# A change to a kernel

A Trainium2 kernel in Tile for eight cores. Each change is traced through the code before it is run; then its result is given, and at the end why.

## The inputs

From the reference program:

~~~python
D_MODEL = 1024
BATCH = 1
SEQ = 1024
DEPTH = 1
D_MIX = D_MODEL
SB_HEADS = 8
HEAD_DIM = 64
SB_WIDTH = SB_HEADS * HEAD_DIM
CONV_GROUPS = 8
CONV_WIDTH = D_MIX - SB_WIDTH
CONV_K = 3
SB_BLOCK = 128
N_KEYS = 128
N_EXPERTS = N_KEYS * N_KEYS
PEER_HEADS = 8
PEER_DK = 256
D_HALF = PEER_DK // 2
PEER_TOPK = 16
PEER_CHUNK = 128
EPS = 1e-6
kernel_name = "hymba_sb_conv_peer_block"
_drawn_inputs = setup_float32
def setup_float32(seed: int = 0) -> dict:
    key = jax.random.key(0)
    ks = jax.random.split(key, 14)
    f32 = jnp.float32
    nrm = lambda k, shape, s: jax.random.normal(k, shape, f32) * s
    gain = lambda k, shape: 1.0 + 0.02 * jax.random.normal(k, shape, f32)
    return {
        "x": jax.random.normal(ks[0], (BATCH, SEQ, D_MODEL), f32),
        "mix_norm_g": gain(ks[1], (DEPTH, D_MODEL)),
        "w_in": nrm(ks[2], (DEPTH, D_MODEL, 3 * SB_WIDTH + 3 * CONV_WIDTH), D_MODEL ** -0.5),
        "conv_w": nrm(ks[3], (DEPTH, CONV_K, CONV_WIDTH), 0.5),
        "conv_b": nrm(ks[4], (DEPTH, CONV_WIDTH), 0.02),
        "attn_out_g": gain(ks[5], (DEPTH, SB_WIDTH)),
        "conv_out_g": gain(ks[6], (DEPTH, CONV_WIDTH)),
        "w_out": nrm(ks[7], (DEPTH, D_MIX, D_MODEL), D_MIX ** -0.5),
        "ffn_norm_g": gain(ks[8], (DEPTH, D_MODEL)),
        "peer_wq": nrm(ks[9], (DEPTH, D_MODEL, PEER_HEADS * PEER_DK), D_MODEL ** -0.5),
        "peer_keys": nrm(ks[10], (DEPTH, 2, PEER_HEADS, N_KEYS, D_HALF), D_HALF ** -0.5),
        "peer_u": nrm(ks[11], (DEPTH, N_EXPERTS, D_MODEL), D_MODEL ** -0.5),
        "peer_v": nrm(ks[12], (DEPTH, N_EXPERTS, D_MODEL), 0.5),
        "final_norm_g": gain(ks[13], (D_MODEL,)),
    }
def setup_float32(seed=0):
    import zlib
    import numpy as np
    out = dict(_drawn_inputs(seed))
    spreads = {}
    factors = {}
    for name, (base, spread) in spreads.items():
        noise = np.random.default_rng([zlib.crc32(name.encode()), seed]).standard_normal(out[name].shape)
        drawn = base * np.exp(spread * noise) if base else spread * noise
        out[name] = __import__('jax').numpy.asarray(drawn.astype(out[name].dtype))
    for name, factor in factors.items():
        out[name] = (out[name] * factor).astype(out[name].dtype)
    return out
def setup_inputs():
    return {k: jnp.asarray(v).astype(jnp.bfloat16) for k, v in setup_float32(0).items()}
~~~

## The kernel

This version passes the check below.

~~~python
import concourse.bass as bass
from concourse import mybir
ACT = mybir.ActivationFunctionType
OP = mybir.AluOpType
BF = mybir.dt.bfloat16
F32 = mybir.dt.float32
I32 = mybir.dt.int32
AX = mybir.AxisListType
GROUPS = [list(range(8))]
def input_shard_spec():
    return {
        "peer_u": (None, ("core_a", "core_b", "hbm"), None),
        "peer_v": (None, ("core_a", "core_b", "hbm"), None),
    }
def kernel(tc, ins, outs):
    nc = tc.nc
    x_d = ins["x"][0]
    w_in_d = ins["w_in"][0]
    w_out_d = ins["w_out"][0]
    wq_d = ins["peer_wq"][0]
    keys_d = ins["peer_keys"][0]
    u_d = ins["peer_u"][0]
    v_d = ins["peer_v"][0]
    out_d = outs[0][0]
    pid = nc.sync.partition_id()
    def exchange(out_ap, in_ap, **pat):
        with tc.collective(replica_groups=GROUPS, shared_outs=[out_ap], sems=1) as cc:
            (recv,) = cc.sems
            inc = cc.remote_dma_broadcast_einops(out_ap, in_ap, remote_sem=recv, **pat)
            cc.wait_inc(recv, inc, acquire=[out_ap])
    pers_cm = tc.sbuf_pool(name="pers", bufs=1)
    pers = pers_cm.__enter__()
    ps_cm = tc.psum_pool(name="psum", bufs=1)
    ps = ps_cm.__enter__()
    def mm_tile(shape=(128, 512), dt=F32):
        return ps.tile(list(shape), dt, name="mm", tag="mm", bufs=3)
    def ut_tile(shape=(128, 8, 128), dt=BF):
        return ps.tile(list(shape), dt, name="ut", tag="ut", bufs=2)
    def av_tile(shape=(128, 512), dt=F32):
        return ps.tile(list(shape), dt, name="av", tag="av", bufs=1)
    def w_tile(shape=(128, 512), dt=F32):
        return ps.tile(list(shape), dt, name="wps", tag="wps", bufs=2)
    def after(inst, target):
        tc.add_manual_dep(inst.ins, target.ins.name, mybir.DependencyInfo(mybir.DependencyClass.Sync, mybir.DependencyReason.DATA), reason="order")
    ut_cm = tc.sbuf_pool(name="utp", bufs=1, side="right")
    utp = ut_cm.__enter__()
    wsrc = pers.tile([128, 512], BF, name="wsrc")
    nc.vector.memset(wsrc[:], 0.0)
    negones = pers.tile([128, 128], BF, name="negones")
    nc.vector.memset(negones[:], -1.0)
    df = pers.tile([128, 128], F32, name="df")
    di = ii = pers.tile([128, 128], I32, name="ii")
    nc.gpsimd.iota(di[:], [[1, 128]], base=0, channel_multiplier=-1)
    nc.vector.tensor_copy(df[:], di[:])
    ident = pers.tile([128, 128], BF, name="ident")
    nc.vector.tensor_single_scalar(ident[:], df[:], 0.0, op=OP.is_equal)
    mhalf = pers.tile([128, 1], F32, name="mhalf")
    nc.vector.memset(mhalf[:], -0.5)
    nc.gpsimd.iota(ii[:], [[1, 128]], base=0, channel_multiplier=0)
    cmask = pers.tile([128, 128], BF, name="cmask")
    negL = pers.tile([128, 128], BF, name="negL")
    half2 = pers.tile([128, 2], BF, name="half2")
    pair = pers.tile([128, 128], F32, name="pair")
    identf = pers.tile([128, 128], F32, name="identf")
    iot = pers.tile([128, 128, 16], BF, name="iot")
    sel = pers.tile([128, 4, 64], BF, name="sel")
    def consts_attention():
        nc.vector.tensor_single_scalar(cmask[:], df[:], 0.0, op=OP.is_gt)
        nc.vector.tensor_scalar(negL[:], df[:], 0.0, -1.0, op0=OP.is_le, op1=OP.mult)
        nc.vector.memset(half2[:], 0.0)
        nc.vector.memset(half2[0:64, 0:1], 1.0)
        nc.vector.memset(half2[64:128, 1:2], 1.0)
    def consts_late(tmp):
        iob = tmp.tile([128, 128], BF, name="iob")
        nc.vector.tensor_copy(iob[:], ii[:])
        nc.vector.tensor_copy(iot[:], iob[:].unsqueeze(2).to_broadcast([128, 128, 16]))
        pmi = tmp.tile([128, 64], I32, name="pmi")
        nc.gpsimd.iota(pmi[:], [[0, 64]], base=0, channel_multiplier=1)
        nc.vector.tensor_single_scalar(pmi[:], pmi[:], 15, op=OP.bitwise_and)
        pmf = tmp.tile([128, 64], F32, name="pmf")
        nc.vector.tensor_copy(pmf[:], pmi[:])
        iof = tmp.tile([128, 64], F32, name="iof")
        nc.vector.tensor_copy(iof[:], ii[:, 0:64])
        nc.vector.tensor_tensor(out=pmf[:], in0=iof[:], in1=pmf[:], op=OP.subtract)
        for pp in range(4):
            nc.vector.tensor_single_scalar(sel[:, pp, :], pmf[:], 16.0 * pp, op=OP.is_equal)
        nc.vector.tensor_tensor(out=pair16[:], in0=sel[:, 0, :], in1=sel[:, 1, :], op=OP.add)
        for pp in (2, 3):
            nc.vector.tensor_tensor(out=pair16[:], in0=pair16[:], in1=sel[:, pp, :], op=OP.add)
    UT = utp.tile([128, 16, 8, 128], BF, name="UT")
    xn_all = [utp.tile([128, 8, 8, 64], BF, name=f"xn_all{h}") for h in range(2)]
    xnT = [pers.tile([128, 8, 64], BF, name=f"xnT{h}") for h in range(2)]
    x1 = [pers.tile([128, 512], F32, name=f"x1_{h}") for h in range(2)]
    keysT = pers.tile([128, 16, 128], BF, name="keysT")
    fg = pers.tile([64, 256], BF, name="fg")
    pair16 = pers.tile([128, 64], F32, name="pair16")
    dr_cm = tc.tile_pool(name="dram", bufs=1, space=bass.MemoryType.DRAM)
    dr = dr_cm.__enter__()
    x1d = [dr.tile([64, 1024], F32, name=f"x1d{h}") for h in range(2)]
    gT = pers.tile([128, 24], F32, name="gT")
    cT = pers.tile([128, 4], F32, name="cT")
    def rstd(ms, scale, rows):
        t = pers.tile([128, ms.shape[1]], F32, name="rs_t", tag="rs_t", bufs=4)
        r = pers.tile([128, ms.shape[1]], F32, name="rs_r", tag="rs_r", bufs=4)
        nc.vector.tensor_scalar(t[:rows], ms, scale, 1e-6, op0=OP.mult, op1=OP.add)
        nc.gpsimd.tensor_tensor(out=r[:rows], in0=t[:rows], in1=mhalf[:rows].to_broadcast([rows, ms.shape[1]]), op=OP.pow)
        return r
    mid_cm = tc.sbuf_pool(name="mid", bufs=1)
    mid = mid_cm.__enter__()
    wq = [mid.tile([128, 4, 2048], BF, name=f"wq{k}", offset=16384 * k) for k in range(2)]
    wout = mid.tile([128, 8, 1024], BF, name="wout", offset=32768)
    us_cm = tc.sbuf_pool(name="ustp", bufs=1, side="right", reuse_waits="tile")
    us = us_cm.__enter__()
    fc_cm = tc.sbuf_pool(name="frontC", bufs=1)
    fc = fc_cm.__enter__()
    fa_cm = tc.sbuf_pool(name="frontA", bufs=1)
    fa = fa_cm.__enter__()
    graw = fc.tile([24, 128], BF, name="graw")
    nc.scalar.dma_start(out=graw[0:8, :], in_=ins["mix_norm_g"][0].rearrange("(r f) -> r f", r=8))
    nc.scalar.dma_start(out=graw[8:16, :], in_=ins["ffn_norm_g"][0].rearrange("(r f) -> r f", r=8))
    nc.scalar.dma_start(out=graw[16:24, 0:64], in_=ins["attn_out_g"][0].rearrange("(r f) -> r f", r=8))
    nc.scalar.dma_start(out=graw[16:24, 64:128], in_=ins["conv_out_g"][0].rearrange("(r f) -> r f", r=8))
    craw = fc.tile([4, 128], BF, name="craw")
    nc.gpsimd.memset(craw[:], 0.0)
    xt = []
    def load_x(n):
        t = mid.tile([128, 1024], BF, name=f"xt{n}", offset=2048 * n)
        nc.sync.dma_start(out=t[:], in_=x_d[n * 128:(n + 1) * 128, :])
        xt.append(t)
    wS = fa.tile([128, 8, 3, 2, 64], BF, name="wS")
    w_in_v = w_in_d.rearrange("(c p) (s f) -> p c s f", p=128, s=6)
    def load_w(s):
        nc.sync.dma_start(out=wS[:, :, s % 3, s // 3, :], in_=w_in_v[:, :, s, bass.ds(pid * 64, 64)])
    load_x(0)
    load_x(1)
    load_w(0)
    load_w(3)
    load_x(2)
    load_x(3)
    for s in (1, 4, 2, 5):
        load_w(s)
    nc.sync.dma_start(out=craw[0:3, 64:128], in_=ins["conv_w"][0][:, bass.ds(pid * 64, 64)])
    nc.sync.dma_start(out=craw[3:4, 64:128], in_=ins["conv_b"][:, bass.ds(pid * 64, 64)])
    for n in range(4, 8):
        load_x(n)
    selr = fa.tile([8, 4, 128], BF, name="selr")
    u_v = u_d.rearrange("(j e) d -> j e d", e=128)
    ust = []
    def load_u(j):
        t = us.tile([128, 1024], BF, name="ust", tag="ust", bufs=12)
        d = nc.sync.dma_start(out=t[:], in_=u_v[j])
        if j >= 6:
            after(d, sqi[0])
        ust.append(t)
    x_own = []
    for h in range(2):
        t = fc.tile([128, 512], BF, name=f"xown{h}")
        for dh in range(2):
            nc.sync.dma_start(out=t[64 * dh:64 * dh + 64, :], in_=x_d[bass.ds(pid * 64 + 512 * h, 64), dh * 512:(dh + 1) * 512])
        x_own.append(t)
    for r0 in (0, 4):
        for part in range(2):
            nc.sync.dma_start(out=wout[64 * part:64 * part + 64, r0:r0 + 4], in_=w_out_d[512 * part + 64 * r0:512 * part + 64 * r0 + 256, :].rearrange("(r p) d -> p r d", p=64))
    for j in range(6):
        load_u(j)
    kraw = us.tile([128, 16, 128], BF, name="kraw")
    wq_v = wq_d.rearrange("(c p) n -> p c n", p=128)
    def load_wq(c, target):
        after(nc.sync.dma_start(out=wq[c // 4][:, c % 4, :], in_=wq_v[:, c, :]), target)
    def load_rest():
        for j in range(6, 16):
            load_u(j)
        for two in range(2):
            nc.sync.dma_start(out=kraw[:, two::2, :], in_=keys_d[two].rearrange("h n d -> n h d"))
        for dq in range(4):
            nc.sync.dma_start(out=fg[16 * dq:16 * dq + 16, :], in_=ins["final_norm_g"][dq * 256:(dq + 1) * 256].unsqueeze(0).to_broadcast([16, 256]))
    def ut_group(j, eng="v"):
        tp = ut_tile()
        for c in range(8):
            nc.tensor.transpose(tp[:, c, :], ust[j][:, c * 128:(c + 1) * 128], ident[:])
        if eng == "a":
            nc.scalar.copy(UT[:, j], tp[:])
        else:
            nc.vector.tensor_copy(UT[:, j], tp[:])
    def keys_group(q):
        tp = ut_tile()
        for k in range(8):
            nc.tensor.transpose(tp[:, k, :], kraw[:, q * 8 + k, :], ident[:])
        nc.vector.tensor_copy(keysT[:, q * 8:(q + 1) * 8, :], tp[:])
    ms_cm = tc.manual_schedule(engines={mybir.EngineType.PE, mybir.EngineType.DVE, mybir.EngineType.Activation})
    ms_cm.__enter__()
    def warm(n):
        wt = av_tile()
        for k in range(n):
            nc.tensor.matmul(wt[:], lhsT=negones[:], rhs=wsrc[:], start=True, stop=True)
    def gains():
        gps = ut_tile([128, 24])
        nc.tensor.transpose(gps[:], graw[:], ident[0:24, 0:24])
        nc.vector.tensor_copy(gT[:], gps[:])
    def conv_gains():
        gps = ut_tile([128, 4])
        nc.tensor.transpose(gps[:], craw[:], ident[0:4, 0:4])
        nc.vector.tensor_copy(cT[:], gps[:])
    g_mix, g_ffn, g_out = gT[:, 0:8], gT[:, 8:16], gT[:, 16:24]
    def scale_w(g):
        for c in range(8):
            w = wS[:, c, g]
            if c >= 5:
                nc.scalar.activation(w, w, ACT.Copy, scale=g_mix[:, c:c + 1])
            else:
                nc.vector.tensor_scalar(w, w, g_mix[:, c:c + 1], None, op0=OP.mult)
    xT = mid.tile([128, 8, 1024], BF, name="xT", offset=16384)
    pj = [fc.tile([128, 1024], BF, name=f"pj{g}") for g in range(3)]
    ssq = [fa.tile([128, 4], F32, name=f"ss{th}") for th in range(2)]
    rb = [fa.tile([128, 512], F32, name=f"rb{th}") for th in range(2)]
    def xtr(n, eng="v"):
        tp = ut_tile()
        for c in range(8):
            nc.tensor.transpose(tp[:, c, :], xt[n][:, c * 128:(c + 1) * 128], ident[:])
        (nc.scalar.copy if eng == "a" else nc.vector.tensor_copy)(xT[:, :, n * 128:(n + 1) * 128], tp[:])
    def sqx(n, eng="a"):
        acc = ssq[n // 4][:, n % 4:n % 4 + 1]
        if eng == "a":
            junk = fa.tile([128, 1024], BF, name="junk", tag="junk", bufs=1)
            nc.scalar.activation(junk[:], xt[n][:], ACT.Square, accum_out=acc)
        else:
            junkv = fa.tile([128, 1024], BF, name="junkv", tag="junkv", bufs=1)
            nc.vector.tensor_tensor_reduce(out=junkv[:], in0=xt[n][:], in1=xt[n][:], scale=1.0, scalar=0.0, op0=OP.mult, op1=OP.add, accum_out=acc)
    rrow = {}
    def rows_a(th):
        rrow[th] = rstd(ssq[th][:], 1.0 / 1024, 128)
    def rows_b(th):
        r = rrow[th]
        rhl = fa.tile([128, 8], BF, name="rhl", tag="rhl", bufs=2)
        nc.vector.tensor_copy(rhl[:, 0:4], r[:])
        nc.vector.tensor_tensor(out=rhl[:, 4:8], in0=r[:], in1=rhl[:, 0:4], op=OP.subtract)
        rTp = ut_tile([8, 128])
        nc.tensor.transpose(rTp[:], rhl[:], ident[:])
        rTs = fa.tile([8, 128], BF, name="rTs", tag="rTs", bufs=2)
        nc.vector.tensor_copy(rTs[:], rTp[:])
        rrow[th] = rTs
    def rows_c(th):
        rbp = w_tile()
        for k in range(4):
            nc.tensor.matmul(rbp[:, k * 128:(k + 1) * 128], lhsT=selr[:, k, :], rhs=rrow[th][:], start=True, stop=True)
        nc.scalar.copy(rb[th][:], rbp[:])
    pps = {}
    def proj_mm(th, g, hooks={}):
        sl = slice(th * 512, (th + 1) * 512)
        p = pps[th, g] = mm_tile()
        for c in range(8):
            if c in hooks:
                hooks[c](th)
            nc.tensor.matmul(p[:], lhsT=wS[:, c, g].rearrange("p a b -> p (a b)"), rhs=xT[:, c, sl], start=(c == 0), stop=(c == 7))
    def proj_ev(th, g, part=None):
        sl = slice(th * 512, (th + 1) * 512)
        p = pps[th, g]
        if part == "q":
            nc.vector.scalar_tensor_tensor(qz[0:64, sl], p[0:64], 0.125, rb[th][0:64], op0=OP.mult, op1=OP.mult)
        elif part == "g":
            nc.vector.tensor_tensor(out=pj[0][64:128, sl], in0=p[64:128], in1=rb[th][64:128], op=OP.mult)
        else:
            nc.vector.tensor_tensor(out=pj[g][:, sl], in0=p[:], in1=rb[th][:], op=OP.mult)
    qz = fc.tile([128, 1024], BF, name="qz")
    nc.gpsimd.memset(qz[64:128, :], 0.0)
    vt = fc.tile([128, 8, 2, 64], BF, name="vt")
    def vtr(th):
        vps = ut_tile([128, 4, 64])
        for k in range(4):
            n = 4 * th + k
            nc.tensor.transpose(vps[:, k, :], pj[2][0:64, n * 128:(n + 1) * 128], ident[0:64, 0:64])
        nc.scalar.copy(vt[:, 4 * th:4 * th + 4], vps[:].unsqueeze(2).to_broadcast([128, 4, 2, 64]))
    consts_attention()
    nc.vector.tensor_single_scalar(identf[:], df[:], 0.0, op=OP.is_equal)
    nc.vector.tensor_copy(pair[:], identf[:])
    for po in (0, 64):
        nc.vector.tensor_copy(pair[po:po + 64, 64 - po:128 - po], identf[po:po + 64, po:po + 64])
    seltmp = fa.tile([8, 4], F32, name="seltmp")
    nc.vector.tensor_tensor(out=seltmp[:], in0=identf[0:8, 0:4], in1=identf[0:8, 4:8], op=OP.add)
    nc.vector.tensor_copy(selr[:], seltmp[:].unsqueeze(2).to_broadcast([8, 4, 128]))
    warm(8)
    xtr(0)
    sqx(0)
    xtr(1)
    sqx(1)
    gains()
    scale_w(0)
    warm(1)
    xtr(2)
    sqx(2)
    xtr(3)
    sqx(3)
    warm(2)
    rows_a(0)
    scale_w(1)
    fb_cm = tc.sbuf_pool(name="frontB", bufs=1)
    fb = fb_cm.__enter__()
    send = fb.tile([128, 1024], BF, name="send")
    hi = slice(64, 128)
    u = fb.tile([128, 1026], BF, name="u")
    nc.vector.memset(u[hi, 0:2], 0.0)
    dg = fb.tile([128, 3, 128], BF, name="dg")
    def conv_taps():
        conv_gains()
        for k in range(3):
            nc.vector.tensor_scalar(dg[hi, k, :], ident[hi, :], cT[hi, k:k + 1], None, op0=OP.mult)
    def conv_u(h):
        a, b = 512 * h, 512 * h + 512
        nc.vector.tensor_tensor(out=u[hi, a + 2:b + 2], in0=pj[1][hi, a:b], in1=pj[2][hi, a:b], op=OP.mult)
    def conv_y(h):
        a, b = 512 * h, 512 * h + 512
        yp = w_tile()
        for k in range(3):
            nc.tensor.matmul(yp[:], lhsT=dg[hi, k, :], rhs=u[hi, a + k:b + k], start=(k == 0), stop=(k == 2))
        nc.vector.scalar_tensor_tensor(send[hi, a:b], yp[hi], cT[hi, 3:4], pj[0][hi, a:b], op0=OP.add, op1=OP.mult)
    kT = pj[1]
    sp, S = {}, {}
    def z1(h, *js):
        for j in js:
            z_one(h, j)
    def z_one(h, j):
        nj = 4 * h + 4
        c0 = max(0, 128 * j - 512 * h)
        zp = mm_tile()
        nc.tensor.matmul(zp[:, c0:512], lhsT=kT[:, j * 128:(j + 1) * 128], rhs=qz[:, 512 * h + c0:512 * h + 512], start=True, stop=True)
        s_ = fb.tile([128, 512], BF, name="sp", tag="sp", bufs=8)
        nc.scalar.activation(s_[:, c0:512], zp[:, c0:512], ACT.Softplus)
        diag = j >= 4 * h
        if diag:
            nc.vector.tensor_tensor(out=s_[:, c0:c0 + 128], in0=s_[:, c0:c0 + 128], in1=cmask[:], op=OP.mult)
        sp[h, j] = (s_, c0, diag)
        if j == nj - 1:
            S[h, j - 1] = s_
        elif j > 0:
            prev = S[h, j]
            nxt = fb.tile([128, 512], BF, name="S", tag="S", bufs=6)
            e0 = c0
            if diag:
                e0 = c0 + 128
                nc.vector.tensor_copy(nxt[:, c0:e0], s_[:, c0:e0])
            if e0 < 512:
                nc.vector.tensor_tensor(out=nxt[:, e0:512], in0=prev[:, e0:512], in1=s_[:, e0:512], op=OP.add)
            S[h, j - 1] = nxt
    ats = {}
    def logits(h, j):
        s_, c0, diag = sp[h, j]
        lp = mm_tile()
        nc.tensor.matmul(lp[:, c0:512], lhsT=kT[:, j * 128:(j + 1) * 128], rhs=qz[:, 512 * h + c0:512 * h + 512], start=True, stop=False)
        if j < 4 * h + 3:
            c1 = sp[h, j + 1][1]
            nc.tensor.matmul(lp[:, c1:512], lhsT=negones[:], rhs=S[h, j][:, c1:512], start=False, stop=False)
        nc.tensor.matmul(lp[:, c0:512], lhsT=negL[:], rhs=s_[:, c0:512], start=False, stop=True)
        at = fb.tile([128, 512], BF, name="at", tag="at", bufs=4)
        nc.scalar.activation(at[:, c0:512], lp[:, c0:512], ACT.Exp)
        if diag:
            nc.vector.tensor_tensor(out=at[:, c0:c0 + 128], in0=at[:, c0:c0 + 128], in1=cmask[:], op=OP.min)
        ats[h, j] = at
    avp = {}
    def av(h, j):
        s_, c0, diag = sp[h, j]
        if j == 4 * h + 3:
            avp[h] = av_tile()
            nc.tensor.matmul(avp[h][:], lhsT=negones[:], rhs=wsrc[:], start=True, stop=False)
        nc.tensor.matmul(avp[h][:, c0:512], lhsT=vt[:, j].rearrange("p a b -> p (a b)"), rhs=ats[h, j][:, c0:512], start=False, stop=(j == 0))
    rvs = []
    def exch_o(h):
        nc.vector.tensor_copy(send[0:64, h * 512:(h + 1) * 512], avp[h][0:64])
        rv = fb.tile([128, 8, 64], BF, name="rv", tag="rv", bufs=1)
        exchange(rv[:], send[:, h * 512:(h + 1) * 512], rearrange="R p (S t) -> S p R t")
        rvs.append(rv)
    sqi = []
    ogs = {}
    def ogain(h):
        rv = rvs[h]
        rg = fb.tile([128, 8, 64], BF, name="rg", tag="rg", bufs=1)
        nc.vector.tensor_tensor(out=rg[:], in0=rv[:], in1=g_out.unsqueeze(2).to_broadcast([128, 8, 64]), op=OP.mult)
        sq = fb.tile([128, 8, 64], BF, name="sq", tag="sq", bufs=1)
        sqi.append(nc.vector.tensor_tensor(out=sq[:], in0=rv[:], in1=rv[:], op=OP.mult))
        ogs[h] = rg, sq
    def oproj(h):
        rg, sq = ogs[h]
        sps = ut_tile([128, 2], F32)
        wps = [w_tile() for _ in range(2)]
        for r in range(8):
            for part in range(2):
                rows_ = slice(64 * part, 64 * part + 64)
                for dh in range(2):
                    nc.tensor.matmul(wps[part][64 * dh:64 * dh + 64, :], lhsT=rg[rows_, r, :], rhs=wout[rows_, r, dh * 512:(dh + 1) * 512], start=(r == 0), stop=(r == 7))
            if r == 1:
                for dh in range(2):
                    for r2_ in range(8):
                        nc.tensor.matmul(sps[64 * dh:64 * dh + 64], lhsT=sq[:, r2_, :], rhs=half2[:], start=(r2_ == 0), stop=(r2_ == 7))
        rr = rstd(sps[:], 1.0 / 512, 128)
        acc = x1[h]
        nc.vector.scalar_tensor_tensor(acc[:], wps[0][:], rr[:, 0:1], x_own[h][:], op0=OP.mult, op1=OP.add)
        nc.vector.scalar_tensor_tensor(acc[:], wps[1][:], rr[:, 1:2], acc[:], op0=OP.mult, op1=OP.add)
        for dh in range(2):
            nc.sync.dma_start(out=x1d[h][:, dh * 512:(dh + 1) * 512], in_=acc[64 * dh:64 * dh + 64, :])
    xnf = [fb.tile([128, 512], F32, name="xnf", tag="xnf", bufs=1) for h in range(2)]
    ss2s = {}
    def fnorm_a(h):
        acc = x1[h]
        junk2 = fb.tile([128, 512], BF, name="junk2", tag="junk2", bufs=1)
        ss2 = fb.tile([128, 1], F32, name="ss2", tag="ss2", bufs=2)
        nc.scalar.activation(junk2[:], acc[:], ACT.Square, accum_out=ss2[:])
        ss2s[h] = ss2
    def fnorm(h):
        acc = x1[h]
        ss2 = ss2s[h]
        sp2 = ut_tile([128, 1], F32)
        nc.tensor.matmul(sp2[:], lhsT=pair[:], rhs=ss2[:], start=True, stop=True)
        r2 = rstd(sp2[:], 1.0 / 1024, 128)
        nc.vector.tensor_scalar(xnf[h][:], acc[:], r2[:, 0:1], None, op0=OP.mult)
    def xntr(h):
        tp = ut_tile([128, 4, 128], F32)
        for k in range(4):
            nc.tensor.transpose(tp[:, k, :], xnf[h][:, k * 128:(k + 1) * 128], identf[:])
        nc.vector.tensor_tensor(out=xnT[h][:].rearrange("p (dh k) t -> p k dh t", dh=2), in0=tp[:].rearrange("p k (dh t) -> p k dh t", dh=2), in1=g_ffn.rearrange("p (dh k) -> p k dh", dh=2).unsqueeze(3).to_broadcast([128, 4, 2, 64]), op=OP.mult)
        exchange(xn_all[h][:], xnT[h][:], repeat="R p c i -> S p R c i")
    proj_mm(0, 0)
    def rows_b0(th):
        rows_b(th)
        scale_w(2)
        sqx(4)
    proj_mm(0, 1, {4: rows_b0, 6: rows_c})
    sqx(5)
    proj_ev(0, 0, "q")
    proj_ev(0, 1)
    xtr(4)
    xtr(5)
    proj_ev(0, 0, "g")
    z1(0, 3, 2, 1, 0)
    logits(0, 3)
    logits(0, 2)
    proj_mm(0, 2)
    sqx(6)
    sqx(7)
    conv_taps()
    proj_ev(0, 2)
    conv_u(0)
    logits(0, 1)
    logits(0, 0)
    vtr(0)
    xtr(6)
    rows_a(1)
    conv_y(0)
    av(0, 3)
    av(0, 2)
    av(0, 1)
    av(0, 0)
    exch_o(0)
    xtr(7)
    proj_mm(1, 0, {3: rows_b, 7: rows_c})
    proj_mm(1, 1)
    proj_ev(1, 0, "q")
    ogain(0)
    proj_ev(1, 1)
    oproj(0)
    for c in range(4):
        load_wq(c, sqi[0])
    load_rest()
    z1(1, 7, 6)
    proj_ev(1, 0, "g")
    ut_group(0)
    z1(1, 5)
    ut_group(1)
    z1(1, 4)
    fnorm_a(0)
    proj_mm(1, 2, {6: lambda th: fnorm(0)})
    proj_ev(1, 2)
    xntr(0)
    z1(1, 3, 2)
    ut_group(2)
    conv_u(1)
    z1(1, 1, 0)
    ut_group(3)
    vtr(1)
    ut_group(4)
    conv_y(1)
    ut_group(5)
    logits(1, 7)
    logits(1, 6)
    ut_group(6)
    logits(1, 5)
    av(1, 7)
    av(1, 6)
    ut_group(7)
    logits(1, 4)
    av(1, 5)
    ut_group(8)
    logits(1, 3)
    av(1, 4)
    ut_group(9)
    logits(1, 2)
    av(1, 3)
    ut_group(10)
    logits(1, 1)
    av(1, 2)
    ut_group(11)
    logits(1, 0)
    av(1, 1)
    ut_group(12)
    ut_group(13)
    av(1, 0)
    exch_o(1)
    ut_group(14)
    ut_group(15, "a")
    keys_group(0)
    keys_group(1)
    us_cm.__exit__(None, None, None)
    gp_cm = tc.sbuf_pool(name="gp", bufs=1, side="right", reuse_waits="tile")
    gp = gp_cm.__enter__()
    G = gp.tile([128, 16, 8, 128], BF, name="G")
    def up(h, j):
        p = mm_tile()
        for c in range(8):
            nc.tensor.matmul(p[:], lhsT=UT[:, j, c, :], rhs=xn_all[h][:, :, c, :], start=(c == 0), stop=(c == 7))
        nc.scalar.activation(G[:, j, 4 * h:4 * h + 4, :].rearrange("p q (r a) -> p r q a", r=8), p[:].rearrange("p (r q a) -> p r q a", r=8, q=4), ACT.Gelu_apprx_tanh)
    up(0, 0)
    ogain(1)
    oproj(1)
    for c in range(4, 8):
        load_wq(c, sqi[1])
    fnorm_a(1)
    up(0, 1)
    up(0, 2)
    fnorm(1)
    up(0, 3)
    xntr(1)
    consts_late(fa)
    up(0, 4)
    up(0, 5)
    fb_cm.__exit__(None, None, None)
    fa_cm.__exit__(None, None, None)
    fc_cm.__exit__(None, None, None)
    gq_cm = tc.sbuf_pool(name="gq", bufs=1, side="right", reuse_waits="tile")
    gq = gq_cm.__enter__()
    qTt = gq.tile([128, 16, 128], BF, name="qTt")
    sc = gq.tile([128, 16, 128], F32, name="sc")
    sci = sc[:].bitcast(I32)
    def qproj(g):
        p = w_tile([128, 4, 128])
        for k in range(4):
            hc = g * 4 + k
            for h in range(2):
                for c in range(8):
                    nc.tensor.matmul(p[:, k, h * 64:(h + 1) * 64], lhsT=wq[c // 4][:, c % 4, hc * 128:(hc + 1) * 128], rhs=xnT[h][:, c, :], start=(c == 0), stop=(c == 7))
        nc.vector.tensor_copy(qTt[:, g * 4:(g + 1) * 4, :], p[:])
    def scores(g):
        p = ut_tile([128, 4, 128], F32)
        for k in range(4):
            hc = g * 4 + k
            nc.tensor.matmul(p[:, k, :], lhsT=qTt[:, hc, :], rhs=keysT[:, hc, :], start=True, stop=True)
        nc.vector.scalar_tensor_tensor(sci[:, g * 4:(g + 1) * 4, :], p[:].bitcast(I32), -128, ii[:].unsqueeze(1).to_broadcast([128, 4, 128]), op0=OP.bitwise_and, op1=OP.bitwise_or)
    qproj(0)
    for g in range(1, 4):
        qproj(g)
        scores(g - 1)
    up(0, 6)
    scores(3)
    ms_cm.__exit__(None, None, None)
    mid_cm.__exit__(None, None, None)
    late_cm = tc.sbuf_pool(name="late", bufs=1, reuse_waits="tile")
    late = late_cm.__enter__()
    V = late.tile([128, 16, 1024], BF, name="V")
    v_v = v_d.rearrange("(j e) d -> e j d", e=128)
    for j in range(0, 16, 4):
        nc.sync.dma_start(out=V[:, j:j + 4, :], in_=v_v[:, j:j + 4, :])
    wrt = [late.tile([128, 8, 16, 32], BF, name="wr", tag="wr", bufs=2) for _ in range(4)]
    rt_cm = tc.sbuf_pool(name="routing", bufs=1, reuse_waits="tile")
    rtp_ = rt_cm.__enter__()
    ws = [rtp_.tile([128, 128, 32], BF, name="ws", tag="ws", bufs=2) for _ in range(4)]
    vals = rtp_.tile([128, 16, 16], F32, name="vals")
    for hc in range(16):
        nc.vector.max(out=vals[:, hc, 0:8], in_=sc[:, hc, :])
        nc.vector.match_replace(out=sc[:, hc, :], in_to_replace=vals[:, hc, 0:8], in_values=sc[:, hc, :], imm_value=-3.0e38)
        nc.vector.max(out=vals[:, hc, 8:16], in_=sc[:, hc, :])
    vv = vals[:].rearrange("p (h two) k -> p h two k", two=2)
    vi = rtp_.tile([128, 16, 16], I32, name="vi")
    nc.vector.tensor_single_scalar(vi[:], vals[:].bitcast(I32), 127, op=OP.bitwise_and)
    viv = vi[:].rearrange("p (h two) k -> p h two k", two=2)
    i1s = rtp_.tile([128, 8, 16], I32, name="i1s")
    nc.vector.tensor_single_scalar(i1s[:], viv[:, :, 0, :], 7, op=OP.logical_shift_left)
    cand = rtp_.tile([128, 8, 16, 16], F32, name="cand")
    ci2 = sc[:].rearrange("p x n -> p (x n)").bitcast(I32)
    ci4 = ci2.rearrange("p (h a b) -> p h a b", h=8, a=16)
    off = rtp_.tile([128, 16], F32, name="off")
    nc.vector.tensor_copy(off[:], vals[:, :, 3])
    vo = rtp_.tile([128, 16, 16], F32, name="vo")
    nc.vector.tensor_tensor(out=vo[:], in0=vals[:], in1=off[:].unsqueeze(2).to_broadcast([128, 16, 16]), op=OP.subtract)
    vov = vo[:].rearrange("p (h two) k -> p h two k", two=2)
    nc.vector.tensor_single_scalar(vov[:, :, 0, :], vov[:, :, 0, :], 1.0 / 64, op=OP.add)
    B4 = [128, 8, 16, 16]
    nc.vector.tensor_tensor(out=cand[:], in0=vov[:, :, 0, :].unsqueeze(3).to_broadcast(B4), in1=vov[:, :, 1, :].unsqueeze(2).to_broadcast(B4), op=OP.add)
    nc.vector.tensor_tensor(out=ci4, in0=i1s[:].unsqueeze(3).to_broadcast(B4), in1=viv[:, :, 1, :].unsqueeze(2).to_broadcast(B4), op=OP.bitwise_or)
    cf = cand[:].rearrange("p h a b -> p (h a b)").bitcast(I32)
    nc.vector.scalar_tensor_tensor(cf, cf, -16384, ci2, op0=OP.bitwise_and, op1=OP.bitwise_or)
    best = rtp_.tile([128, 8, 16], F32, name="best")
    for hh in range(8):
        cv = cand[:, hh].rearrange("p a b -> p (a b)")
        nc.vector.max(out=best[:, hh, 0:8], in_=cv)
        nc.vector.match_replace(out=cv, in_to_replace=best[:, hh, 0:8], in_values=cv, imm_value=-3.0e38)
        nc.vector.max(out=best[:, hh, 8:16], in_=cv)
    bi = best[:].bitcast(I32)
    r1i = rtp_.tile([128, 128], I32, name="r1i")
    r2i = rtp_.tile([128, 128], I32, name="r2i")
    bif = bi.rearrange("p h k -> p (h k)")
    nc.vector.tensor_scalar(r1i[:], bif, 7, 127, op0=OP.logical_shift_right, op1=OP.bitwise_and)
    nc.vector.tensor_single_scalar(r2i[:], bif, 127, op=OP.bitwise_and)
    rt = rtp_.tile([128, 3, 128], BF, name="rt")
    nc.vector.tensor_copy(rt[:, 0, :], r1i[:])
    nc.vector.tensor_copy(rt[:, 1, :], r2i[:])
    ex = rtp_.tile([128, 8, 16], F32, name="ex")
    nc.vector.tensor_tensor(out=ex[:], in0=best[:], in1=best[:, :, 0:1].to_broadcast([128, 8, 16]), op=OP.subtract)
    th_ = rtp_.tile([128, 8, 16], F32, name="th_")
    nc.scalar.activation(th_[:], ex[:], ACT.Tanh, scale=0.5)
    nc.vector.tensor_scalar(ex[:], th_[:], -1.0, 1.0, op0=OP.mult, op1=OP.add)
    nc.vector.reciprocal(ex[:], ex[:])
    nc.vector.scalar_tensor_tensor(ex[:], th_[:], 1.0, ex[:], op0=OP.add, op1=OP.mult)
    sm = rtp_.tile([128, 8], F32, name="sm")
    nc.vector.tensor_reduce(out=sm[:], in_=ex[:], axis=AX.X, op=OP.add)
    nc.vector.reciprocal(sm[:], sm[:])
    nc.vector.tensor_tensor(out=rt[:, 2, :].rearrange("p (h k) -> p h k", h=8), in0=ex[:], in1=sm[:].unsqueeze(2).to_broadcast([128, 8, 16]), op=OP.mult)
    rtp = ut_tile([128, 3, 128])
    for k in range(3):
        nc.tensor.transpose(rtp[:, k, :], rt[:, k, :], ident[:])
    rT = rtp_.tile([128, 3, 128], BF, name="rT")
    nc.vector.tensor_copy(rT[:], rtp[:])
    wr = []
    for q in range(4):
        for t16 in range(2):
            o2 = rtp_.tile([128, 128, 16], BF, name="o2", tag="o2", bufs=2)
            o1 = rtp_.tile([128, 128, 16], BF, name="o1", tag="o1", bufs=2)
            tsl = slice(q * 32 + t16 * 16, q * 32 + t16 * 16 + 16)
            col = lambda k: rT[:, k, tsl].unsqueeze(1).to_broadcast([128, 128, 16])
            nc.vector.tensor_tensor(out=o2[:], in0=iot[:], in1=col(1), op=OP.is_equal)
            nc.vector.tensor_tensor(out=o1[:], in0=iot[:], in1=col(0), op=OP.is_equal)
            nc.vector.tensor_tensor(out=o1[:], in0=o1[:], in1=col(2), op=OP.mult)
            for t4 in range(4):
                wp = w_tile([128, 4, 128])
                for k in range(4):
                    nc.tensor.matmul(wp[:, k, :], lhsT=o2[:, :, t4 * 4 + k], rhs=o1[:, :, t4 * 4 + k], start=True, stop=True)
                tb = t16 * 16 + t4 * 4
                nc.scalar.copy(ws[q][:, :, tb:tb + 4].rearrange("p i t -> p t i"), wp[:])
        wrq = wrt[q]
        exchange(wrq[:].rearrange("p r j t -> p r (j t)"), ws[q][:].rearrange("p (s j) t -> p s (j t)", s=8), rearrange="R p S x -> S p R x")
        wr.append(wrq)
    rt_cm.__exit__(None, None, None)
    for h in range(2):
        for j in range(16):
            if h or j > 6:
                up(h, j)
    tail_cm = tc.sbuf_pool(name="tail", bufs=1, reuse_waits="tile")
    tail = tail_cm.__enter__()
    eps = tail.tile([64, 1], F32, name="eps")
    nc.vector.memset(eps[:], 1e-6)
    x1q = tail.tile([64, 8, 256], F32, name="x1q")
    for pc in range(8):
        h, pp = pc // 4, pc % 4
        nc.sync.dma_start(out=x1q[:, pc, :], in_=x1d[h][16 * pp:16 * pp + 16, :].rearrange("t (q c) -> q t c", q=4))
    for pc in range(8):
        h, pp = pc // 4, pc % 4
        last = pc == 7
        q, o = pc // 2, (pc % 2) * 16
        g3 = G[:, :, pc, :].rearrange("p j (r a) -> p j r a", r=8)
        nc.vector.tensor_tensor(out=g3, in0=g3, in1=wr[q][:, :, :, o:o + 16].rearrange("p r j a -> p j r a"), op=OP.mult)
        rp = tail.tile([128, 1024], BF, name="rp", tag="rp", bufs=2)
        pb = [tail.tile([128, 512], BF, name=f"pb{dh}", tag=f"pb{dh}", bufs=2) for dh in range(2)]
        F = av_tile([64, 256])
        for dh in range(2):
            dp = mm_tile()
            for j in range(16):
                nc.tensor.matmul(dp[:], lhsT=G[:, j, pc, :], rhs=V[:, j, dh * 512:(dh + 1) * 512], start=(j == 0), stop=(j == 15))
            if last:
                nc.scalar.copy(pb[dh][:, 0:256], dp[:, 0:256])
                nc.vector.tensor_copy(pb[dh][:, 256:512], dp[:, 256:512])
            elif dh == 0:
                nc.scalar.copy(pb[dh][:], dp[:])
            else:
                nc.vector.tensor_copy(pb[dh][:], dp[:])
        for dh in range(2):
            exchange(rp[:, 512 * dh:512 * dh + 512], pb[dh][:], rearrange="R (S a) d -> S (R a) d")
            for k in range(2):
                dq = 2 * dh + k
                nc.tensor.matmul(F[:], lhsT=sel[:, dq, :], rhs=rp[:, dq * 256:(dq + 1) * 256], start=(dq == 0), stop=(dq == 3))
        nc.vector.tensor_tensor(out=x1q[:, pc, :], in0=F[:], in1=x1q[:, pc, :], op=OP.add)
        junk3 = tail.tile([64, 256], F32, name="junk3", tag="junk3", bufs=2)
        ss3 = tail.tile([64, 1], F32, name="ss3", tag="ss3", bufs=2)
        nc.scalar.activation(junk3[:], x1q[:, pc, :], ACT.Square, accum_out=ss3[:])
        sp3 = ut_tile([64, 1], F32)
        nc.tensor.matmul(sp3[:], lhsT=pair16[0:64, :], rhs=ss3[:], start=True, stop=True)
        r3 = tail.tile([64, 1], F32, name="r3", tag="r3", bufs=2)
        nc.scalar.activation(r3[:], sp3[:], ACT.Sqrt, scale=1.0 / 1024, bias=eps[:])
        nc.vector.reciprocal(r3[:], r3[:])
        ob = tail.tile([64, 256], BF, name="ob", tag="ob", bufs=2)
        nc.vector.scalar_tensor_tensor(ob[:], x1q[:, pc, :], r3[:, 0:1], fg[:], op0=OP.mult, op1=OP.mult)
        og = tail.tile([64, 8, 256], BF, name="og", tag="og", bufs=2)
        exchange(og[:], ob[:], repeat="R p d -> S p R d")
        o_v = out_d.rearrange("(h r i) d -> h i r d", h=2, r=8)
        for dq in range(4):
            nc.sync.dma_start(out=o_v[h, 16 * pp:16 * pp + 16, :, dq * 256:(dq + 1) * 256], in_=og[16 * dq:16 * dq + 16])
    tail_cm.__exit__(None, None, None)
    late_cm.__exit__(None, None, None)
    gq_cm.__exit__(None, None, None)
    gp_cm.__exit__(None, None, None)
    ut_cm.__exit__(None, None, None)
    ps_cm.__exit__(None, None, None)
    dr_cm.__exit__(None, None, None)
    pers_cm.__exit__(None, None, None)
~~~

## The check

Each version is built for the chip and then run in the instruction-level simulator with its race detector on. The run must end, and the outputs must be finite and agree with the reference within bounds. A version can fail by a data race, a semaphore race, a deadlock, NaN or inf, wrong values, a read of memory that it has not written, or a refusal by the build. The simulator fills memory that was never written with NaN and refuses most reads of bytes that still belong to an earlier tile. Tile gives a tile its slot at its first write; tiles of one tag take their slots in the order in which the code first writes them, while other ready work may be reordered; a deadlock over slots is found when the kernel is built. The race detector takes semaphore waits and drains, with what follows from them, as order. Queue order serves between TensorE's matmuls and transposes, except in the row-tile case below; on another engine it does not order a compute instruction's write after an earlier compute instruction's read, whatever the distance. It also counts as data races, when nothing orders them, two engines on one PSUM bank and 32-partition quadrant, reads included; two matmuls from different row tiles of one tiling mode into one bank and quadrant; and two Pool instructions in which different Q7 cores both read or both write the same 16 partitions, the cores being counted from each operand's start partition. A wait on an engine's compute instruction covers its earlier compute instructions. Most reads of SBUF or PSUM bytes last written under another tensor's name are refused, padding included.

## Change 1, to the kernel above

~~~diff
--- before.py
+++ after.py
@@ -658,35 +658,46 @@
     for pc in range(8):
         h, pp = pc // 4, pc % 4
         nc.sync.dma_start(out=x1q[:, pc, :], in_=x1d[h][16 * pp:16 * pp + 16, :].rearrange("t (q c) -> q t c", q=4))
-    for pc in range(8):
-        h, pp = pc // 4, pc % 4
-        last = pc == 7
+    rps, pbs = {}, {}
+    def gate(pc):
         q, o = pc // 2, (pc % 2) * 16
         g3 = G[:, :, pc, :].rearrange("p j (r a) -> p j r a", r=8)
         nc.vector.tensor_tensor(out=g3, in0=g3, in1=wr[q][:, :, :, o:o + 16].rearrange("p r j a -> p j r a"), op=OP.mult)
-        rp = tail.tile([128, 1024], BF, name="rp", tag="rp", bufs=2)
-        pb = [tail.tile([128, 512], BF, name=f"pb{dh}", tag=f"pb{dh}", bufs=2) for dh in range(2)]
+    def down(pc, dh, between=None):
+        if dh == 0:
+            pbs[pc] = tail.tile([128, 1024], BF, name="pb", tag="pb", bufs=2)
+        pb = pbs[pc]
+        dp = mm_tile()
+        for j in range(16):
+            if j == 7 and between:
+                between()
+            nc.tensor.matmul(dp[:], lhsT=G[:, j, pc, :], rhs=V[:, j, dh * 512:(dh + 1) * 512], start=(j == 0), stop=(j == 15))
+        o = 512 * dh
+        if pc == 7 and dh == 1:
+            nc.scalar.copy(pb[:, o:o + 256], dp[:, 0:256])
+            nc.vector.tensor_copy(pb[:, o + 256:o + 512], dp[:, 256:512])
+        elif dh == 0:
+            nc.scalar.copy(pb[:, 0:512], dp[:])
+        else:
+            nc.vector.tensor_copy(pb[:, 512:1024], dp[:])
+    def spread(pc, lo=0, hi_=1024):
+        if lo == 0:
+            rps[pc] = tail.tile([128, 1024], BF, name="rp", tag="rp", bufs=3)
+        exchange(rps[pc][:, lo:hi_], pbs[pc][:, lo:hi_], rearrange="R (S a) d -> S (R a) d")
+    sss = {}
+    def finish_a(pc):
+        rp = rps[pc]
         F = av_tile([64, 256])
-        for dh in range(2):
-            dp = mm_tile()
-            for j in range(16):
-                nc.tensor.matmul(dp[:], lhsT=G[:, j, pc, :], rhs=V[:, j, dh * 512:(dh + 1) * 512], start=(j == 0), stop=(j == 15))
-            if last:
-                nc.scalar.copy(pb[dh][:, 0:256], dp[:, 0:256])
-                nc.vector.tensor_copy(pb[dh][:, 256:512], dp[:, 256:512])
-            elif dh == 0:
-                nc.scalar.copy(pb[dh][:], dp[:])
-            else:
-                nc.vector.tensor_copy(pb[dh][:], dp[:])
-        for dh in range(2):
-            exchange(rp[:, 512 * dh:512 * dh + 512], pb[dh][:], rearrange="R (S a) d -> S (R a) d")
-            for k in range(2):
-                dq = 2 * dh + k
-                nc.tensor.matmul(F[:], lhsT=sel[:, dq, :], rhs=rp[:, dq * 256:(dq + 1) * 256], start=(dq == 0), stop=(dq == 3))
+        for dq in range(4):
+            nc.tensor.matmul(F[:], lhsT=sel[:, dq, :], rhs=rp[:, dq * 256:(dq + 1) * 256], start=(dq == 0), stop=(dq == 3))
         nc.vector.tensor_tensor(out=x1q[:, pc, :], in0=F[:], in1=x1q[:, pc, :], op=OP.add)
         junk3 = tail.tile([64, 256], F32, name="junk3", tag="junk3", bufs=2)
         ss3 = tail.tile([64, 1], F32, name="ss3", tag="ss3", bufs=2)
         nc.scalar.activation(junk3[:], x1q[:, pc, :], ACT.Square, accum_out=ss3[:])
+        sss[pc] = ss3
+    def finish_b(pc):
+        h, pp = pc // 4, pc % 4
+        ss3 = sss[pc]
         sp3 = ut_tile([64, 1], F32)
         nc.tensor.matmul(sp3[:], lhsT=pair16[0:64, :], rhs=ss3[:], start=True, stop=True)
         r3 = tail.tile([64, 1], F32, name="r3", tag="r3", bufs=2)
@@ -699,6 +710,22 @@
         o_v = out_d.rearrange("(h r i) d -> h i r d", h=2, r=8)
         for dq in range(4):
             nc.sync.dma_start(out=o_v[h, 16 * pp:16 * pp + 16, :, dq * 256:(dq + 1) * 256], in_=og[16 * dq:16 * dq + 16])
+    ET = mybir.EngineType
+    with tc.manual_schedule(engines={ET.PE, ET.DVE, ET.Activation, ET.Pool}):
+        gate(0)
+        gate(1)
+        down(0, 0)
+        down(0, 1)
+        spread(0)
+        for pc in range(1, 8):
+            if pc < 7:
+                gate(pc + 1)
+            down(pc, 0)
+            finish_a(pc - 1)
+            down(pc, 1, lambda: finish_b(pc - 1))
+            spread(pc)
+        finish_a(7)
+        finish_b(7)
     tail_cm.__exit__(None, None, None)
     late_cm.__exit__(None, None, None)
     gq_cm.__exit__(None, None, None)
~~~

### Trace

**1. The diff, hunk by hunk.**
- Hunk 1 replaces the per-`pc` loop body by functions. `gate(pc)` holds the in-place multiply of `G[:, :, pc, :]` by `wr[pc // 2]`.
- `down(pc, dh, between)` holds the 16 matmuls into `mm_tile()`. The evacuation goes to one `pb` tile [128, 1024], tag `pb`, bufs=2, in place of tags `pb0` and `pb1`.
- `spread` does one exchange of 1024 columns into `rp`, now bufs=3, in place of two of 512.
- `finish_a` holds the four F matmuls, the `x1q` add and the Square. `finish_b` holds the `sp3` matmul, the Sqrt, `ob`, the `og` exchange and the output DMAs.
- Hunk 2 runs these inside `tc.manual_schedule(engines={ET.PE, ET.DVE, ET.Activation, ET.Pool})`. Before the change, the tail was outside any manual schedule.

**2. Names and closures.** `lambda: finish_b(pc - 1)` is called inside the same trip's `down(pc, 1, ...)`, so `pc` is the current trip: 0 at the first, 3 at the middle trip pc=4, 6 at the last. `finish_b` defines its own `h, pp`, and `down` its own `o`. `last` has no remaining reader. The default arguments of `spread` always cover 0:1024. Names are sound.

**3. Values of the exchange.** Does one 1024-wide exchange deliver what two 512-wide ones did? The pattern `"R (S a) d -> S (R a) d"` leaves `d` alone, so columns 0:512 and 512:1024 land as before. F sums `dq` 0..3 with start at 0 and stop at 3, over 256-column pieces. For pc=7, dh=1 the pieces 512:768 (ScalarE) and 768:1024 (VectorE) complete the tile. The arithmetic is unchanged.

**4. PSUM.** `between` puts the `sp3` matmul between j=6 and j=7 of an open group. `sp3` is in a `ut` bank and the group in an `mm` bank. The Trainium skill's PSUM page says `first_mm` clears only the bank that holds the output, so the partial sum of `dp` survives. The K=64 row tile of `sp3` does not share a bank with `dp`. F has the single `av` slot: F(1)'s first matmul waits for the add that reads F(0), and that add depends on nothing later. For pc=7, ScalarE and VectorE read one `dp` bank, and Tile's bank tracking orders such a pair; manual order on each engine does not remove it.

**5. Order among the new instructions.** For trip pc=1:
- PE: `down(1,0)`, F(0), seven matmuls, `sp3`(0), nine matmuls.
- VectorE: `gate(2)`, add(0), reciprocal(0), `ob`(0), the copy of `pb`(1) columns 512:1024.
- ScalarE: the copy of `pb`(1) columns 0:512, Square(0), Sqrt(0).

Add(0) needs F(0), which needs `spread(0)`, already issued. `og`(0) needs `ob`(0) only. Trip 7 has the same shape with no gate. Taken alone the tail has no cycle, and `rp` with 3 slots and `pb` with 2 are freed by older trips.

**6. Space.** Tail per partition: `eps` padded to 32, `x1q` 8192, `rp` 6144, `pb` 4096, `junk3` 2048, `ob` 1024, `og` 8192, and small tiles, about 29.7 KB. `routing`, which held the same place, has 16384 for `ws`, 16384 for `o1` and `o2`, 8192 for `cand` and more, about 48 KB. It fits.

**7. What `gate` waits for and what waits for it.** `wrt = [late.tile(..., tag="wr", bufs=2) for _ in range(4)]` has four tiles on two slots. `wrt[0]` is read by gates 0 and 1, `wrt[1]` by gates 2 and 3. `wrt[2]` gets its slot at the exchange of q=2, so that exchange waits for gates 0 and 1. `wrt[3]` gets its slot at the exchange of q=3, which waits for gates 2 and 3, since `wrt[2]`, written earlier, has taken the first freed slot. Both exchanges stand in the code before the gates. In the old version the gates could move ahead of other VectorE work, as each needs only `G` and its `wr`.

**8. Where gates 2 and 3 now stand.** VectorE's fixed order begins `gate(0)`, `gate(1)`, the copy of `pb`(0) columns 512:1024, `gate(2)`, add(0) on `x1q`, reciprocal(0), `ob`(0), the copy of `pb`(1), `gate(3)`. So `gate(2)` is behind a write of `pb`(0), and `gate(3)` is also behind a read of `x1q`, a write of `ob`(0), and, through F(0), the arrival in `rp`(0). All of these are tail tiles.

**9. What the tail tiles wait for.** `tail` opens on the left after `rt_cm.__exit__` with `reuse_waits="tile"`, so it takes routing's place above `late`, and a tail tile waits for the routing tiles under its bytes. The first routing tiles are `ws`, two slots at 0..8191 and 8192..16383. `ws[3]` is released only after the exchange of q=3 has read it. In declaration order `eps` is at 0..31, `x1q` at 32..8223, `pb` at 8224..12319 and `rp` at 12320..18463. `x1q`, `rp` and `pb` each overlap the second `ws` slot. With `ws[3]` in the first slot, `x1q` still overlaps it. The allocator's exact placement is not printed. The tail spans all of 0..29 KB, however, so some tail tile lies over `ws[3]`, and nearly all of them stand before `gate(3)`.

**10. The cycle closed.** `ws[3]` is held until the q=3 exchange. That exchange needs `wrt[3]`'s slot, hence `gate(3)`. `gate(3)` follows add(0) on VectorE by manual order. Add(0) needs `x1q` and `rp`(0). These need the bytes of `ws[3]`. Does any edge give way? The q=3 exchange is outside the manual region and may move, but a free Pool queue does not give it a slot. Two `wr` slots cannot serve it earlier, as both `wrt[1]` and `wrt[2]` still have unissued readers. Gates 0 and 1 come first and free only q=2.

**11. Other places.** `gate(6)` needs `wr[3]` and is further along the same chain. No operand is new to its engine, and no unwritten byte is read: both halves of `pb` precede `spread`.

**12. Weighing.** The arithmetic, PSUM use and space hold. The fixed VectorE order sets `gate(3)` behind tail tiles whose bytes cannot be freed before `gate(3)`. That is a slot cycle on every schedule which keeps the manual order, and it would be found when the kernel is built. The remaining doubt is the unprinted placement of pools. The forecast is a deadlock.

Verdict before the run: it deadlocks (chance of passing: 13 in 100).

### Result

The version deadlocked.

~~~text
concourse.bass_interp.DeadlockException: Deadlock detected!
Tile wr_1475 (needed by I-1838, InstRemoteDMABroadcastHostgenTriggerAnt from kernel.py::27) is waiting for a slot of tag 'wr' (without tag= or offset=, a tile's tag is its name) of pool 'late' (bufs=2); all of that tag's slots are held by wr_1473, wr_1474.
If the tiles on a line above must be live at the same time, raise bufs= for their tag or give some of them another tag.
Core 0, ins I-1840, InstRemoteDMABroadcastHostgenTriggerAnt from kernel.py::29 deadlocked waiting for instruction I-1838, InstRemoteDMABroadcastHostgenTriggerAnt from kernel.py::27 to complete in instruction I-1840
Core 0, ins I-1841, InstRemoteWaitInc from kernel.py::30 deadlocked waiting for instruction I-1840, InstRemoteDMABroadcastHostgenTriggerAnt from kernel.py::29 to complete in instruction I-1841
Core 0, ins I-1841, InstRemoteWaitInc from kernel.py::30 deadlocked waiting for instruction I-1838, InstRemoteDMABroadcastHostgenTriggerAnt from kernel.py::27 to start in instruction I-1841
Core 0, ins I-1842, BassTilePoolBoundary (release boundary of pool routing) from kernel.py::648 deadlocked waiting for instruction I-1840, InstRemoteDMABroadcastHostgenTriggerAnt from kernel.py::29 to complete in instruction I-1842
Core 0, ins I-1842, BassTilePoolBoundary (release boundary of pool routing) from kernel.py::648 deadlocked waiting for instruction I-2915, BassTileRelease from test.py::544 to start in instruction I-1842
Core 0, ins I-2093, BassTilePoolBoundary (alloc boundary of pool tail) from kernel.py::654 deadlocked waiting for instruction I-1842, BassTilePoolBoundary (release boundary of pool routing) from kernel.py::648 to start in instruction I-2093
Core 0, ins I-2097, InstMemset from kernel.py::656 deadlocked waiting for instruction I-2093, BassTilePoolBoundary (alloc boundary of pool tail) from kernel.py::654 to complete in instruction I-2097
[cut]
~~~

## Trying a fix

Steps 7 to 10 found it. wr_1475 is wrt[3]: I-1838 opens the q=3 exchange, just before I-1842, and wr_1473 waits for `gate(2)` and `gate(3)`. Tail boundary I-2093 waits for routing boundary I-1842. A repair must put both gates ahead of VectorE's first tail instruction.

~~~diff
--- before.py
+++ after.py
@@ -715,9 +715,11 @@
         gate(0)
         gate(1)
+        gate(2)
+        gate(3)
         down(0, 0)
         down(0, 1)
         spread(0)
         for pc in range(1, 8):
-            if pc < 7:
+            if 3 <= pc < 7:
                 gate(pc + 1)
             down(pc, 0)
~~~

Gates 0 to 3 now need only G, wr[0] and wr[1], so both slots can be handed on before any tail byte is needed. Gates 4 to 7 follow one trip ahead and no wr tile waits behind them. Each gate still runs once, and no tile or slot count changes. The risk is a second deadlock hidden in the tail's fixed order, or a further wait placed before the region's first gates; neither is visible in the code. Chance of passing: 84 in 100.

The patched version passed the check.

The run confirms that the order is enough for the check; the patched version was not run on a chip. The patch cures the fault. It gives up the trip-by-trip place of gates 2 and 3: VectorE's first `pb` copy now stands behind both. The cause's "must" is too strong: the `eps` memset is VectorE's first tail instruction in the code and still precedes the gates, outside the manual order. The numbers bear out that I-1838 is of the q=3 exchange: I-1840 and I-1841 come from the same helper, and the release boundary of `routing`, I-1842, follows them directly.

## Why change 1 failed

A tile of a full tag waits for the last readers of the tile whose slot it takes. When those readers stand in a manual order, everything ahead of them on that engine must be able to run first. Here an instruction ahead of them needed a pool that opens only after the waiting exchange has read its source.

In the kernel before change 1 the gates also follow the opening of `tail`, but no manual order held them there, so they could be moved ahead.

On a chip. The build stops while the instructions are being ordered, so no program exists and nothing reaches a chip.

The trace in hindsight. The forecast of a deadlock was right, and by the real cause, which steps 7, 8 and 10 found.

Step 9 rested on a guessed pool placement. Its "a tail tile waits for the routing tiles under its bytes" is not the link printed: the memset waits for the alloc boundary of `tail`, and that waits for the release boundary of `routing`. The byte offsets in step 9, and step 10's "These need the bytes of `ws[3]`", are therefore not what the message turns on. The boundary wait closes the cycle wherever the tiles lie, which settles step 12's doubt. The patched version leaves the pools as they were, changes only where the gates stand, and passes.

To carry over. When a loop is put under a manual engine order, list each instruction that frees a slot needed by an earlier exchange, and check that nothing ahead of it in that order waits for that exchange, whether for its data or, as here, for a pool that opens only after that exchange's source pool is released.
